# A change to a kernel

A Trainium2 kernel in raw Bass. Each change is traced through the code before it is run; then its result is given, and at the end why.

## The inputs

From the reference program:

~~~python
D_MODEL = 1024
BATCH = 1
SEQ = 256
DEPTH = 2
N_MIXERS = 2
D_FF = 2816
HG_HEADS = 8
HG_KEY = D_MODEL // HG_HEADS
HG_VAL = D_MODEL // HG_HEADS
HG_CHUNK = 64
FOX_HEADS = 16
FOX_HEAD_DIM = D_MODEL // FOX_HEADS
Q_BLOCK = 128
N_HG_LAYERS = (DEPTH + 1) // 2
N_FOX_LAYERS = DEPTH // 2
EPS = 1e-6
MASK_VALUE = -1e30
MIN_GATE = 1e-30
N_A_LAYERS = DEPTH // 2
N_B_LAYERS = DEPTH - N_A_LAYERS
CONV_WIDTH = 3
N_HEADS = 16
N_KV_GROUPS = 4
HEADS_PER_GROUP = N_HEADS // N_KV_GROUPS
HEAD_DIM = D_MODEL // N_HEADS
N_BRANCH = 3
CMP_BLOCK = 32
CMP_STRIDE = 16
CMP_HIDDEN = 2 * HEAD_DIM
SLC_BLOCK = 64
N_SELECT = 16
WINDOW = 512
N_BUCKETS = 32
MAX_EXACT = N_BUCKETS // 2
MAX_DISTANCE = 4096
NEG = -1e30
BIG = 1e30
_drawn_inputs = setup_inputs
def setup_inputs(seed=0):
    out = dict(first_inputs(seed))
    for name, value in second_inputs(seed + 1).items():
        if name != "x":
            out[name + "_2"] = value
    return out
def setup_inputs(seed=0):
    import zlib
    import numpy as np
    out = dict(_drawn_inputs(seed))
    spreads = {}
    factors = {'fox_q_norm_g': 5.418,
     'fox_k_norm_g': 6.003,
     'ffn1_norm_2': 5.656,
     'ffn2_norm_2': 8.0,
     'attn_q_norm_2': 8.0,
     'kv_norm_2': 8.0,
     'k_norm_2': 8.0,
     'cmp_pe_k_2': 8.0,
     'cmp_pe_v_2': 27.456,
     'rel_bias_2': 4.354}
    for name, (base, spread) in spreads.items():
        noise = np.random.default_rng([zlib.crc32(name.encode()), seed]).standard_normal(out[name].shape)
        drawn = base * np.exp(spread * noise) if base else spread * noise
        out[name] = __import__('jax').numpy.asarray(drawn.astype(out[name].dtype))
    for name, factor in factors.items():
        out[name] = (out[name] * factor).astype(out[name].dtype)
    return out
~~~

## The kernel

This version passes the check below. Parts that the changes do not touch are left out, as marked.

~~~python
from contextlib import ExitStack
import numpy as np
import concourse.bass as bass
import concourse.mybir as mybir
from concourse.alu_op_type import AluOpType as ALU
ACT = mybir.ActivationFunctionType
AX = mybir.AxisListType
F32 = mybir.dt.float32
F32R = mybir.dt.float32r
I32 = mybir.dt.int32
P = 128
D = 1024
KT = D // P
T = 256
NT = T // P
# ... lines 16 to 23 left out
FOX_HEADS = NSA_HEADS = 16
# ... lines 25 to 29 left out
N_BUCKETS, MAX_EXACT, MAX_DISTANCE = 32, 16, 4096
REL_ROWS = N_BUCKETS + 1
REL_W = 512
# ... lines 33 to 47 left out
class Counter:
    def __init__(self, prog, name, step=1):
        self.prog, self.step, self.n = prog, step, 0
        self.sem = prog.stack.enter_context(prog.nc.semaphore(name))
        self.name = name
        prog.counters.append(self)
    def mark(self, ins):
        ins.then_inc(self.sem, self.step)
        self.n += 1
        return Point(self, self.n, self.prog.loop)
class Engine:
    def __init__(self, prog, eng, name):
        self.prog, self.queue, self.done = prog, eng, Counter(prog, "done_" + name)
        self.met, self.pending = {}, {}
    def mark(self, ins):
        return self.done.mark(ins)
    def wait(self, *points, fixed=False):
        cur = self.prog.loop
        for p in points:
            if p is None:
                continue
            c, k = p.counter, p.k
            if p.loop is not None and p.loop is not cur:
                k += (p.loop.n - 1) * p.loop.per.get(c.name, 0)
            moves = cur is not None and not fixed and cur.per.get(c.name, 0) > 0
            if not moves and self.met.get(c.name, 0) >= k:
                continue
            before = self.pending.get(c)
            assert before is None or before[0] == moves, c.name
            self.pending[c] = (moves, max(k, before[1] if before else 0))
    def flush(self):
        return self.eng
    @property
    def eng(self):
        cur = self.prog.loop
        for c, (moves, k) in self.pending.items():
            if moves:
                self.queue.wait_ge(c.sem, (cur.var * cur.per[c.name] + k) * c.step)
            else:
                self.queue.wait_ge(c.sem, k * c.step)
                self.met[c.name] = k
        self.pending = {}
        return self.queue
class Program:
    def __init__(self, nc, stack):
        self.nc, self.stack, self.loop, self.counters = nc, stack, None, []
        self.pe = Engine(self, nc.tensor, "pe")
        self.act = Engine(self, nc.scalar, "act")
        self.dve = Engine(self, nc.vector, "dve")
        self.sp = Engine(self, nc.sync, "sp")
        self.pool = Engine(self, nc.gpsimd, "pool")
    def repeat(self, n, per, body):
        et = mybir.EngineType
        start = {c.name: c.n for c in self.counters}
        self.loop = Loop(n, per)
        with self.nc.Fori(0, n, engines=(et.Activation, et.PE, et.DVE, et.SP)) as i:
            self.loop.var = i
            body(i)
        for c in self.counters:
            grown = c.n - start[c.name]
            assert grown == per.get(c.name, 0), (c.name, grown)
            c.n += (n - 1) * grown
        self.loop = None
class Kernel:
    def __init__(self, nc, stack, t):
        self.nc, self.stack, self.t = nc, stack, t
        g = self.g = Program(nc, stack)
        self.pe, self.act, self.dve, self.sp, self.pool = g.pe, g.act, g.dve, g.sp, g.pool
        sb = self.sb
        self.x = sb("x_tok", [P, NT, D])
        self.xt_hi = sb("xt_hi", [P, KT, T], F32R)
        self.xt_lo = sb("xt_lo", [P, KT, T], F32R)
        self.xg = sb("xt_full", [P, 2, CW])
        self.raw = sb("raw_in", [P, 2, KT // 2, CW])
        self.raw_out = sb("raw_out", [P, FC // P, D])
        self.w_hi = sb("w_hi", [P, 2, KT, CW], F32R)
        self.w_lo = sb("w_lo", [P, 2, KT, CW], F32R)
        self.wo_hi = sb("wo_hi", [P, FC // P, D], F32R)
        self.wo_lo = sb("wo_lo", [P, FC // P, D], F32R)
        self.silu = sb("silu", [P, NT, FC])
        self.h = sb("h_tok", [P, NT, FC])
        self.ht_hi = sb("ht_hi", [P, FC // P * NT, P], F32R)
        self.ht_lo = sb("ht_lo", [P, FC // P * NT, P], F32R)
        self.ident = sb("ident", [P, P])
        self.gains = sb("gains", [P, G_ROWS])
        self.rstd = sb("rstd", [P, NT])
        self.diag = sb("diag", [P, NT, P])
        self.sq_junk = sb("sq_junk", [P, CW])
        self.hn = sb("row_sums", [P, NT, 8])
        self.masks = sb("masks", [P, 8, P], I32)
        self.rowmask = sb("rowmask", [P, NT])
        self.og = sb("hg_gain", [P, P])[:]
        self.lbs = sb("lower_bound", [P, 2, KT])
        self.arena = sb("arena", [P, ARENA])
        self.small = sb("small", [P, 2, 5, 16])
        self.bank = [self.ps(f"bank{t}", [P, CW]) for t in range(2)]
        self.acc = [self.ps(f"acc{i}", [P, CW]) for i in range(4)]
        self.tr = [self.ps(f"tr{i}", [P, CW]) for i in range(2)]
# ... lines 146 to 151 stand in the diff
        self.split_lo = [None, None, None]
        self.used = [None, None]
        self.w_ready = [[None, None], [None, None]]
        self.used_out = None
        self.par = 0
        self.bank_free = [None, None]
        self.acc_free = [None] * 4
        self.tr_free = [None, None]
        self.queue = []
        self.tasks = []
        self.splits = []
        self.fill = None
        self.x_ready, self.x_half = [None, None], [[None, None], [None, None]]
    def sb(self, name, shape, dt=F32):
        return self.stack.enter_context(self.nc.sbuf_tensor(name, shape, dt))
    def ps(self, name, shape):
        return self.stack.enter_context(self.nc.psum_tensor(name, shape, F32))
    def area(self, at, *shape, parts=P):
        n = int(np.prod(shape))
        assert at + n <= ARENA
        v = self.arena[0:parts, at:at + n]
        if len(shape) == 2:
            v = v.rearrange("p (a b) -> p a b", a=shape[0])
        elif len(shape) == 3:
            v = v.rearrange("p (a b c) -> p a b c", a=shape[0], b=shape[1])
        elif len(shape) == 4:
            v = v.rearrange("p (a b c d) -> p a b c d", a=shape[0], b=shape[1], c=shape[2])
        return v
    def a(self, out, src, func, *after, **kw):
        self.act.wait(*after)
        return self.act.mark(self.act.eng.activation(out, src, func, **kw))
    def tt(self, out, x, y, op, *after):
        self.dve.wait(*after)
        return self.dve.mark(self.dve.eng.tensor_tensor(out, x, y, op))
    def ts(self, out, x, s1, s2, op0, op1, *after):
        self.dve.wait(*after)
        if op1 is None:
            return self.dve.mark(self.dve.eng.tensor_scalar(out, x, s1, None, op0))
        return self.dve.mark(self.dve.eng.tensor_scalar(out, x, s1, s2, op0, op1))
    def stt(self, out, x, s, y, op0, op1, *after):
        self.dve.wait(*after)
        return self.dve.mark(self.dve.eng.scalar_tensor_tensor(out, x, s, y, op0, op1))
    def red(self, out, x, op, *after, **kw):
        self.dve.wait(*after)
        return self.dve.mark(self.dve.eng.tensor_reduce(out, x, AX.X, op, **kw))
    def mm(self, out, lhs, rhs, *after, start=True, stop=True):
        self.pe.wait(*after)
        return self.pe.mark(self.pe.eng.matmul(out, lhs, rhs, start=start, stop=stop))
    def split_piece(self, s, dst_hi, dst_lo, raw, parts, free, by_tile=False):
        act, dve, sp = self.act, self.dve, self.sp
        sp.wait(self.split_lo[s])
        for to, src in parts:
            landed = self.landed[s].mark(sp.eng.dma_start(to(raw), src))
        def split(hi, lo, r):
            act.wait(landed, free)
            self.split_hi[s] = act.mark(act.eng.activation(hi, r, ACT.Copy))
            dve.wait(self.split_hi[s])
            self.split_lo[s] = dve.mark(dve.eng.tensor_tensor(lo, r, hi.bitcast(F32), ALU.subtract))
        n = raw.shape[1]
        if by_tile:
            return [lambda k=k: split(dst_hi[:, k], dst_lo[:, k], raw[:, k]) for k in range(n)]
        split(dst_hi, dst_lo, raw)
    def prefetch(self, piece, par, parts, w=CW):
        sl = (slice(None), par, slice(piece * KT // 2, (piece + 1) * KT // 2), slice(0, w))
        self.splits = self.split_piece(piece, self.w_hi[sl], self.w_lo[sl], self.raw[:, piece, :, 0:w], parts,
                                       self.used[par], by_tile=bool(self.fill)) or []
    def prefetch_out(self, src, by_tile=False):
        return self.split_piece(2, self.wo_hi[:], self.wo_lo[:], self.raw_out[:], [(lambda r: r, src)],
                                None if by_tile else self.used_out, by_tile)
    def ffn_src(self, w_in, c):
        v = w_in.rearrange("(k p) (g n) -> p k g n", p=P, g=2)
        if not isinstance(c, int):
            c = self.sp.queue.snap(c)
        return lambda piece: [
            (lambda r, g=g: r[:, :, g * FC:(g + 1) * FC],
             v[:, piece * KT // 2:(piece + 1) * KT // 2, g, bass.ds(c * FC, FC)]) for g in range(2)]
    def mat_src(self, w, c0, wd=CW):
        v = w.rearrange("(k p) n -> p k n", p=P)
        return lambda piece: [(lambda r: r, v[:, piece * KT // 2:(piece + 1) * KT // 2, c0:c0 + wd])]
    def kv_pair_src(self, w):
# ... lines 232 to 292 left out
        for half in range(2):
# ... lines 294 to 377 left out
    def ffn(self, w_in, w_out, gain, last=False):
# ... lines 379 to 410 left out
        def second(c, start, stop):
            pe.wait(self.ht_at, self.split_lo[2])
            for t in range(NT):
                for half in range(2):
                    a = 2 * t + half
                    if start:
                        pe.wait(self.acc_free[a])
# ... lines 418 to 485 left out
        for t in range(NT):
            for half in range(2):
# ... lines 488 to 490 left out
                self.acc_free[a] = self.x_ready[t]
# ... lines 492 to 587 left out
    def fox(self):
# ... lines 589 to 606 left out
        load = lambda d, s_: self.arena_in.mark(self.act.eng.dma_start(d, s_))
        load(select, self.t["c_select"])
        load(upto, self.t["c_upto"])
        load(causal, self.t["c_causal"].rearrange("p a b -> p (a b)"))
        b_f = self.t["fox_b_f"]
        here = load(bf, bass.AP(tensor=b_f.tensor, offset=b_f.offset, ap=[[0, P], [1, FOX_HEADS]]))
# ... lines 613 to 640 left out
        def read(t, p):
            turn_todo()
            h = self.small[:, t, 3, :]
            p = self.bank_free[t] = self.tt(z[:, t], self.bank[t][:, 0:FOX_HEADS], bf, ALU.add, p, here)
# ... lines 645 to 651 left out
        def cumulate():
            pe.wait(set_at, here, *self.tr_free)
# ... lines 654 to 689 left out
        def values(i):
            h, t = steps[i]
            a = 2 * t + h // 8
            pe.wait(st["pt", i], v_at[h // 8], self.acc_free[a])
# ... lines 694 to 705 left out
        def normalise():
            self.dve.wait(st["exp", len(steps) - 1])
            inv_at = self.dve.mark(self.dve.eng.reciprocal(den, den))
            for t in range(NT):
                for half in range(2):
                    r = den[:, t, 8 * half:8 * half + 8].unsqueeze(2).to_broadcast([P, 8, DH])
                    o3 = tmp[:, t, half * CW:(half + 1) * CW].rearrange("p (h d) -> p h d", h=8)
                    scaled[t, half] = self.acc_free[2 * t + half] = self.tt(
# ... lines 714 to 757 left out
    def hgrn(self):
# ... lines 759 to 797 left out
        def scores_step(level, grp):
# ... lines 799 to 802 left out
            for tile in range(NT if level <= 7 else 1):
                a = 2 * (n % 2) + tile
                acc = self.acc[a]
                pe.wait(*ready[level, grp], self.acc_free[a])
# ... lines 807 to 832 left out
            for a, tile, p in made:
# ... lines 834 to 848 left out
                self.acc_free[a] = q
# ... lines 850 to 852 left out
        def values(grp, t):
            a = 2 * grp + t
            pe.wait(state["pt"][grp], state["half"], state["cross"][grp], self.v_at, self.acc_free[a])
# ... lines 856 to 861 left out
                    p = self.mm(o, score(2), v[:, 0, hc], start=False, stop=True)
            o_at[grp, t] = p
            p = self.a(self.sq_junk[:], self.acc[a][:], ACT.Square, p, self.sq_free, self.sq_junk_at)
            self.sq_free = self.red(sums[:, 4 * a:4 * a + 4], self.sq_junk[:].rearrange("p (h d) -> p h d", h=4),
                                    ALU.add, p, self.rms_free[0])
            square_at.append(self.sq_free)
        def roots():
            p = self.ts(ms, sums, 1.0 / P, EPS, ALU.mult, ALU.add, *square_at)
            dve.wait(p)
            p = dve.mark(dve.eng.reciprocal(sums, ms))
            self.root_at = self.a(r, sums, ACT.Sqrt, p)
        gated = {}
        def gate(grp, t):
            a = 2 * grp + t
            for h in range(4):
                hc, gc = slice(h * P, (h + 1) * P), slice((4 * grp + h) * P, (4 * grp + h + 1) * P)
                gated[t, grp] = self.stt(self.out_hg(grp, t)[:, hc], self.acc[a][:, hc], r[:, 4 * a + h:4 * a + h + 1],
                                         g[:, t, gc], ALU.mult, ALU.mult, o_at[grp, t], self.root_at, g_at[grp, t])
            self.acc_free[a] = self.rms_free[0] = gated[t, grp]
        todo = [lambda lv=lv, grp=grp: scores_step(lv, grp) for lv in range(9) for grp in range(2)]
        todo += [lambda grp=grp, t=t: values(grp, t) for grp in range(2) for t in range(NT)]
        todo.append(roots)
        slot = {"n": 0}
        def fill():
            slot["n"] += 1
            if slot["n"] % 2 and todo:
                todo.pop(0)()
        self.fill = fill
        for i in range(2):
            def read(t, p, i=i):
                self.v_at = self.bank_free[t] = self.a(v[:, t, i * CW:(i + 1) * CW], self.bank[t][:], ACT.Copy, p)
            self.chunk(read)
        g_at = {}
        for i in range(2):
            def read(t, p, i=i):
                c = g[:, t, i * CW:(i + 1) * CW].rearrange("p (h d) -> p h d", h=4)
                self.bank_free[t] = self.a(c, self.bank[t][:].rearrange("p (h d) -> p h d", h=4), ACT.Silu, p)
                g_at[i, t] = self.tt(c, c, self.og.unsqueeze(1).to_broadcast([P, 4, P]), ALU.mult,
                                     self.bank_free[t])
                if i == 1:
                    while todo:
                        todo.pop(0)()
                    if t == 0:
                        gate(0, 0)
                        gate(0, 1)
                    gate(1, t)
            self.chunk(read)
        self.fill = None
        self.xg_free = [g_at[1, 1], g_at[1, 1]]
        self.to_xt(lambda t, k: self.out_hg(k // 4, t)[:, (k % 4) * P:(k % 4 + 1) * P],
                   ready=[(gated[t, 0], gated[t, 1]) for t in range(NT)])
        self.out_projection()
    def out_hg(self, grp, t):
        return self.area(4096, 2, NT, CW)[:, grp, t]
    KV_T, KV_V, KV_CT, KV_CV, KV_CB = 0, 2048, 3072, 3136, 4160
    def kv_chunks(self):
        w = self.t["w_kv_2"]
        return [(self.kv_pair_src(w), CW)] + [(self.mat_src(w, c * CW), CW) for c in (1, 2)]
    def kv_areas(self):
        class Areas:
            pass
        a = Areas()
        a.kt = self.area(self.KV_T, 2, GROUPS, T)
        a.vv = self.area(self.KV_V, 2, NT, GROUPS * DH)
        a.kct = self.area(self.KV_CT, GROUPS, NB_CMP)
        a.vcb = self.area(self.KV_CV, 2, CW)
        a.cb = self.area(self.KV_CB, NT, NSA_HEADS, NB_CMP)
        a.w1 = self.area(4672, CMP_BLOCK, P)
        a.kv0 = self.area(8768, GROUPS, T)
        a.blk = [self.area(9792, GROUPS, T), self.area(10816, GROUPS, T)]
        a.dup = self.area(11840, 2, GROUPS, 2, DH)
        a.w2 = self.area(12864, 2, DH)
        a.hid = self.area(12992, 2, GROUPS * NC_CMP + 4)
        a.kc = self.area(13120, GROUPS, 2, DH)
        a.vc = self.area(13632, GROUPS, DH)
        a.relb = self.area(13888, NSA_HEADS)
        return a
    def kv_prepare(self):
        t_, a = self.t, self.kv_areas()
        pe, act, pool = self.pe, self.act, self.pool
# ... lines 942 to 954 stand in the diff
        set_at = pool.mark(pool.eng.memset(kct, 0.0))
        self.kv_here, self.kv_set = here, set_at
        rb = relb[0:REL_ROWS]
        rows = self.area(8768, REL_W)
        n = NSA_HEADS * REL_W
        scr = self.bias_rows = self.nc.dram_tensor("bias_rows", (P, NSA_HEADS, REL_W), F32, kind="Internal").ap()
        def by_distance():
            p = self.mm(self.acc[0][0:NSA_HEADS, :], rb, oh[0:REL_ROWS, 1], here, set_at, self.acc_free[0])
            p = self.acc_free[0] = self.a(rows[0:NSA_HEADS], self.acc[0][0:NSA_HEADS, :], ACT.Copy, p)
            act.wait(p)
            r_ap = rows[0:NSA_HEADS].unsqueeze(1).to_broadcast([NSA_HEADS, P, REL_W])
            self.bias_wrote = self.scratch.mark(act.eng.dma_start(scr.rearrange("c h w -> h c w"), r_ap))
        def by_block(t, half):
            pe.wait(here, set_at, self.acc_free[1])
            for b in range(8 * half, 8 * half + 8):
                first = T + t * P - CMP_STRIDE * b - (CMP_BLOCK - 1) if b < NC_CMP else 0
                o = self.acc[1][:].rearrange("p (t h n) -> p t n h", t=NT, h=NSA_HEADS)[:, t, b]
                self.bias_done = self.mm(o, oh[0:REL_ROWS, 0, first:first + P], rb)
# ... lines 973 to 979 stand in the diff
        w2, hid, kc, vc = a.w2, a.hid, a.kc, a.vc
        pe, act, dve, pool = self.pe, self.act, self.dve, self.pool
        here, set_at, wrote, bias_done = self.kv_here, self.kv_set, self.bias_wrote, self.bias_done
        self.to_xt(self.x_tile, gain=G_KV, normed=True)
        def read0(t, p):
            self.kv0_at = self.bank_free[t] = self.a(
                kv0[:, 2 * t:2 * t + 2], self.bank[t][:].rearrange("p (f n) -> p f n", f=2), ACT.Copy, p, wrote)
        self.chunk(read0, feature_major=True)
        blk_at = []
        for j in range(2):
            pe_col = self.gains[:, G_PE + 16 * j:G_PE + 16 * j + 16].unsqueeze(1).to_broadcast(
                [P, GROUPS * T // 16, 16])
            blk_at.append(self.tt(blk[j].rearrange("p g (n j) -> p (g n) j", j=16),
                                  kv0.rearrange("p g (n j) -> p (g n) j", j=16), pe_col, ALU.add,
                                  self.kv0_at, bias_done))
        todo = []
        def branch(br):
            def read(t, p):
                while todo:
                    todo.pop(0)()
                self.dve.wait(self.dup_free[t], bias_done)
                self.v_pts.append(self.a(vv[:, br, t], self.bank[t][:, GROUPS * DH:CW], ACT.Copy, p))
                n = self.normed_heads(t, p, dup[:, t], dup=2, width=GROUPS * DH)
                def later():
                    self.k_pts.append(self.turn_heads(
                        t, lambda j: dup[:, t, j].rearrange("p a d -> p (a d)"),
                        kt[:, br, :, t * P:(t + 1) * P], G_KN + 1 + br, n))
                    self.dup_free[t] = self.turned_at
                todo.append(later)
            return read
        self.dup_free, self.v_pts, self.k_pts = [None, None], [], []
        for br in range(2):
            self.chunk(branch(br))
# ... lines 1013 to 1019 stand in the diff
                p = self.mm(o.rearrange("p (g n) -> p g n", g=GROUPS), w1[rows_, j],
                            b[rows_, :, n0:n0 + NC_CMP, j % 16], start=(j == 0), stop=(j == CMP_BLOCK - 1))
            at["hidden", kv] = p
        def gelu():
            for kv in range(2):
                at["hid", kv] = self.acc_free[2 + kv] = self.a(
                    hid[:, kv, 0:GROUPS * NC_CMP], self.acc[2 + kv][:, 0:GROUPS * NC_CMP], ACT.Gelu_apprx_tanh,
                    at["hidden", kv])
            tb = self.area(4672, NSA_HEADS, T)
            scr = self.bias_rows
            act.wait(at["hid", 1], wrote)
            src = bass.AP(tensor=scr.tensor, offset=scr.offset + P - 1,
                          ap=[[NSA_HEADS * REL_W - 1, P], [REL_W, NSA_HEADS], [1, T]])
            self.tb_at = self.scratch.mark(act.eng.dma_start(tb, src))
        n = NC_CMP
        out = self.acc[0]
        def outputs():
            pe.wait(at["hid", 0], at["hid", 1], self.acc_free[0])
            for kv in range(2):
                for g in range(GROUPS):
                    i = kv * GROUPS + g
                    p = self.mm(out[0:NC_CMP, i * DH:(i + 1) * DH], hid[:, kv, g * NC_CMP:(g + 1) * NC_CMP],
                                w2[:, kv])
            ss, ms, r = (self.small[0:n, 0, j, 0:GROUPS] for j in range(3))
            k3 = out[0:n, 0:GROUPS * DH].rearrange("p (g d) -> p g d", g=GROUPS)
            sq = self.sq_junk[0:n, 0:GROUPS * DH].rearrange("p (g d) -> p g d", g=GROUPS)
            vc_at = self.a(vc[0:n], out[0:n, GROUPS * DH:CW].rearrange("p (g d) -> p g d", g=GROUPS), ACT.Copy, p)
            q = self.a(sq, k3, ACT.Square, p, self.sq_free, self.sq_junk_at)
            q = self.red(ss, sq, ALU.add, q, self.rms_free[0])
            self.sq_free = q
            q = self.ts(ms, ss, 1.0 / DH, EPS, ALU.mult, ALU.add, q)
            dve.wait(q)
            q = dve.mark(dve.eng.reciprocal(ss, ms))
            q = self.a(r, ss, ACT.Sqrt, q)
            for j in range(2):
                q = self.tt(kc[0:n, :, j], k3, r.unsqueeze(2).to_broadcast([n, GROUPS, DH]), ALU.mult, q, p)
            self.rms_free[0] = self.acc_free[0] = at["kc"] = q
            act.wait(vc_at, set_at)
            for h in range(NSA_HEADS):
                row, col = (h % 8) * NB_CMP, (h % 8) * DH
                self.vcb_at = self.arena_in.mark(act.eng.dma_start(
                    vcb[row:row + n, h // 8, col:col + DH], vc[0:n, h * GROUPS // NSA_HEADS]))
        def turn_keys():
            pe.wait(at["kc"], self.tr_free[0])
            for g in range(GROUPS):
                ins = pe.eng.transpose(self.tr[0][:, g * NB_CMP:g * NB_CMP + n],
                                       kc[0:n, g].rearrange("p a d -> p (a d)"), self.ident[0:n, 0:n])
            p = pe.mark(ins)
            self.tr_free[0] = self.kct_at = self.a(
                kct[:, :, 0:n], self.tr[0][:, 0:GROUPS * NB_CMP].rearrange("p (g n) -> p g n", g=GROUPS)[:, :, 0:n],
                ACT.Copy, p, set_at, scale=self.gains[:, G_KN:G_KN + 1])
        nothing = lambda: None
        at = {}
        self.tasks = todo + [lambda kv=kv, q=q: hidden(kv, q) for kv in range(2) for q in range(4)] + [
            nothing, gelu, nothing, nothing, outputs, nothing, nothing, nothing, nothing, turn_keys]
    def nsa_chunks(self):
        w = self.t["attn_w_q_2"][0]
        return ([(self.mat_src(w, 0), CW), (self.mat_src(w, D, 3 * NSA_HEADS), 3 * NSA_HEADS), (self.mat_src(w, CW), CW)]
                + [(self.mat_src(self.t["attn_w_o_2"][0], c * CW), CW) for c in range(D // CW)])
    def nsa(self):
        H = NSA_HEADS
        assert T // 64 <= 16 and T <= 512
        kt = self.area(self.KV_T, 2, GROUPS, T)
        vv = self.area(self.KV_V, 2, NT, GROUPS * DH)
        kct = self.area(self.KV_CT, GROUPS, NB_CMP)
        vcb = self.area(self.KV_CV, 2, CW)
        cb = self.area(self.KV_CB, NT, H, NB_CMP)
        tb = self.area(4672, H, T)
        qt = self.area(8768, KT, T)
        tmp = self.area(10816, NT, D)
        s_buf = self.area(12864, 2, 2, T)
        gates = self.area(13888, NT, H, 3)
        nm, den = self.area(13984, NT, 2, H), self.area(14048, NT, 2, H)
        coef = self.area(14112, NT, 2, H)
        cpt = self.area(14176, P)
        pt = self.xg
        pe, act, dve = self.pe, self.act, self.dve
        self.to_xt(self.x_tile, gain=G_MIX + 8, normed=True)
        g_at = self.ts(self.gains[:, G_NSAQ:G_NSAQ + 1], self.gains[:, G_NSAQ:G_NSAQ + 1], DH ** -0.5, None,
                       ALU.mult, None)
# ... lines 1100 to 1128 left out
        def cmp_scores(t, half):
            sc = cmp_views(t)[0]
            for odd in range(2):
                pe.wait(self.acc_free[odd], *q_pts[half], self.kct_at)
# ... lines 1133 to 1138 left out
                self.acc_free[odd] = cmp_at[t] = self.tt(
# ... lines 1140 to 1158 left out
        def cmp_values(t, half):
            pe.wait(self.vcb_at, self.acc_free[0])
            self.cmp_pv = p = self.mm(self.acc[0][:], cpt, vcb[:, half], cmp_at[t])
            self.acc_free[0] = o_at[t, half] = self.a(
# ... lines 1163 to 1196 left out
        def values(i):
# ... lines 1198 to 1200 left out
            pe.wait(st["pt", i], self.acc_free[a], *self.v_pts)
# ... lines 1202 to 1207 left out
            if i % 4 == 3:
# ... lines 1209 to 1216 left out
                self.acc_free[a] = q
# ... lines 1218 to 1227 left out
        def mixed(half):
            a, s_, g_, u, v_ = cmp_scores, cmp_softmax, cmp_gates, cmp_turn, cmp_values
            parts = [[(a, 0), (a, 1)], [(s_, 0), (s_, 1)], [(g_, 0), (g_, 1)], [(u, 0)], [(v_, 0), (u, 1)], [(v_, 1)]]
# ... lines 1231 to 1250 left out
    def begin(self, stages):
# ... lines 1252 to 1261 left out
        def load(dst, src):
            return put.mark(act.eng.dma_start(dst, src))
        load(self.ident[:], t["c_ident"])
        flat = lambda a: a.rearrange("a (k n) -> (a k) n", n=P)
        load(rows[0:48, 0, :], t["norm_g"].rearrange("a b (k n) -> (a b k) n", n=P))
        load(rows[48:64, 0, :], flat(t["ffn1_norm_2"]))
        load(rows[64:80, 0, :], flat(t["mix_norm_2"]))
        load(rows[80:96, 0, :], flat(t["ffn2_norm_2"]))
        load(rows[96:104, 0, :], t["kv_norm_2"].rearrange("(k n) -> k n", n=P))
        load(rows[104:128, 0, :], t["conv_w_2"].rearrange("a b (k n) -> (a b k) n", n=P))
        load(rows[0:8, 1, :], flat(t["hg_lb_logits"]))
        for half in range(2):
            c = slice(half * DH, (half + 1) * DH)
            load(rows[8:9, 1, c], t["fox_q_norm_g"])
            load(rows[9:10, 1, c], t["fox_k_norm_g"])
            load(rows[10:11, 1, c], t["attn_q_norm_2"])
            load(rows[11:14, 1, c], t["k_norm_2"])
        load(rows[14:46, 1, 0:DH], t["cmp_pe_k_2"])
        load(rows[14:46, 1, DH:P], t["cmp_pe_v_2"])
        load(self.masks[:], t["c_masks"])
        load(self.rowmask[:], t["c_rowmask"])
        og = t["hg_out_norm_g"]
        load(self.og, bass.AP(tensor=og.tensor, offset=og.offset, ap=[[0, P], [1, P]]))
        last = load(self.x[:], x)
# ... lines 1286 to 1322 left out
    MIXER_CHUNKS = {"conv": conv_chunks, "hgrn": hgrn_chunks, "fox": fox_chunks, "kv": kv_chunks,
                    "nsa": nsa_chunks}
    MIXERS = {"conv": conv, "hgrn": hgrn, "fox": fox, "kv": kv, "nsa": nsa}
    def run(self, stages):
        self.queue = [c for s in stages for c in self.chunks_of(s)]
        self.begin(stages)
        for s, following in zip(stages, stages[1:] + [None]):
            if s[0] == "ffn":
                if following == ("kv",):
# ... lines 1332 to 1337 left out
def rel_tables():
    n = np.arange(T)
    nf = np.maximum(n, 1).astype(np.float32)
    large = MAX_EXACT + (np.log(nf / np.float32(MAX_EXACT)) / np.float32(np.log(MAX_DISTANCE / MAX_EXACT))
                         * np.float32(N_BUCKETS - MAX_EXACT)).astype(np.int32)
    bucket = np.where(n < MAX_EXACT, n, np.minimum(large, N_BUCKETS - 1))
    tables = np.zeros((2, REL_ROWS, REL_W), np.float32)
    for which, rel in enumerate((np.arange(REL_W) - T, T - 1 - np.arange(REL_W))):
        row = np.where(rel < 0, N_BUCKETS, bucket[np.clip(rel, 0, T - 1)])
        tables[which, row, np.arange(REL_W)] = 1.0
    return tables
def constants():
# ... lines 1350 to 1362 left out
    return {
# ... lines 1364 to 1368 left out
        "c_rel": rel_tables(),
# ... lines 1370 to 1377 left out
def all_stages(t):
    f_in, f_out = t["ffn_w_in"], t["ffn_w_out"]
    i1, o1, i2, o2 = t["ffn1_w_in_2"], t["ffn1_w_out_2"], t["ffn2_w_in_2"], t["ffn2_w_out_2"]
    return [
# ... lines 1382 to 1390 left out
        ("kv",),
# ... lines 1392 to 1395 left out
NAMES = [
# ... lines 1397 to 1400 left out
    "k_norm_2", "cmp_pe_k_2", "cmp_pe_v_2", "cmp_w1_k_2", "cmp_w2_k_2", "cmp_w1_v_2", "cmp_w2_v_2",
    "rel_bias_2",
# ... lines 1403 to 1415 left out
~~~

## The check

Each version is built for the chip and then run in the instruction-level simulator with its race detector on. The run must end, and the outputs must be finite and agree with the reference within bounds. A version can fail by a data race, a semaphore race, a deadlock, NaN or inf, wrong values, a read of memory that it has not written, or a refusal by the build. The simulator fills memory that was never written with NaN and refuses most reads of bytes that still belong to an earlier tile.

## Change 1, to the kernel above

~~~diff
--- before.py
+++ after.py
@@ -146,6 +146,7 @@
         self.landed = [Counter(g, f"landed_{n}", 16) for n in ("a", "b", "out")]
         self.consts_in = Counter(g, "consts_in", 16)
         self.arena_in = Counter(g, "arena_in", 16)
+        self.rel_in = Counter(g, "rel_in", 16)
         self.scratch = Counter(g, "scratch", 16)
         self.stored = Counter(g, "stored", 16)
         self.split_hi = [None, None, None]
@@ -942,13 +943,14 @@
         kct, vcb, cb, w1, w2, relb = a.kct, a.vcb, a.cb, a.w1, a.w2, a.relb
         act.wait(*self.x_ready)
         load = lambda d, s_: self.arena_in.mark(act.eng.dma_start(d, s_))
+        load_rel = lambda d, s_: self.rel_in.mark(act.eng.dma_start(d, s_))
+        load_rel(relb[0:N_BUCKETS], t_["rel_bias_2"])
+        oh = self.area(9792, 2, REL_W)
+        here = load_rel(oh[0:REL_ROWS], t_["c_rel"].rearrange("a r w -> r a w"))
         load(w1[0:DH], t_["cmp_w1_k_2"].rearrange("(j d) h -> d j h", d=DH))
         load(w1[DH:P], t_["cmp_w1_v_2"].rearrange("(j d) h -> d j h", d=DH))
         load(w2[:, 0], t_["cmp_w2_k_2"])
-        load(w2[:, 1], t_["cmp_w2_v_2"])
-        load(relb[0:N_BUCKETS], t_["rel_bias_2"])
-        oh = self.area(9792, 2, REL_W)
-        here = load(oh[0:REL_ROWS], t_["c_rel"].rearrange("a r w -> r a w"))
+        self.w_cmp_at = load(w2[:, 1], t_["cmp_w2_v_2"])
         pool.wait(*self.x_ready)
         pool.wait(pool.mark(pool.eng.memset(relb[N_BUCKETS:REL_ROWS], NEG)))
         pool.wait(pool.mark(pool.eng.memset(vcb, 0.0)))
@@ -973,7 +975,7 @@
         def keep():
             self.acc_free[1] = self.cb_at = self.a(
                 cb, self.acc[1][:].rearrange("p (t h n) -> p t h n", t=NT, h=NSA_HEADS), ACT.Copy, self.bias_done)
-        return [by_distance] + [lambda t=t, half=half: by_block(t, half) for t in range(NT) for half in range(2)] + [keep]
+        return [lambda: None] * 8 + [by_distance] + [lambda t=t, half=half: by_block(t, half) for t in range(NT) for half in range(2)] + [keep]
     def kv(self):
         a = self.kv_areas()
         kt, vv, kct, vcb, w1, kv0, blk, dup = a.kt, a.vv, a.kct, a.vcb, a.w1, a.kv0, a.blk, a.dup
@@ -1013,7 +1015,7 @@
         def hidden(kv, q):
             rows_ = slice(kv * DH, (kv + 1) * DH)
             o = self.acc[2 + kv][:, 0:GROUPS * NC_CMP]
-            pe.wait(*blk_at, here, self.acc_free[2 + kv])
+            pe.wait(*blk_at, self.w_cmp_at, self.acc_free[2 + kv])
             for j in range(8 * q, 8 * q + 8):
                 b = blk[j // 16].rearrange("p g (n j) -> p g n j", j=16)
                 n0 = j // 16
~~~

### Trace

1. Hunks in order.
   - A new counter `rel_in`, step 16: one more semaphore.
   - `kv_prepare`: the `relb` and `oh` loads move to the front of the ACT queue and count on `rel_in`. `here` becomes `rel_in` 2. The four `w1`/`w2` loads stay on `arena_in`, and their last point is `self.w_cmp_at`.
   - The returned task list gains eight empty tasks at its head; `by_distance` (acc[0]), `by_block` (acc[1]) and `keep` follow.
   - `hidden` waits `self.w_cmp_at` in place of `here`.

2. Semaphore values on `rel_in`. The loads are `relb[0:N_BUCKETS]` (k=1) and `oh[0:REL_ROWS]` (k=2), so the wait is 32. The Trainium skill states that two DMAs sharing a semaphore may interleave their sixteen increments, and that only the full count proves landing. 32 is the total of everything ever marked on this counter, so both tables have landed when it passes. No third increment exists.

3. Semaphore values on `arena_in`. With base B from earlier mixers, the four loads make B+4, and `w_cmp_at` waits 16(B+4). Could a later increment satisfy it early? The next `arena_in` marks in the printed kv code are the sixteen `vcb` loads in `outputs`. They follow `act.wait(vc_at, set_at)`; `vc_at` reads acc[0] after matmuls that wait `at["hid", ...]`, which follows `hidden` on PE, which passed `w_cmp_at`. The increments are therefore ordered after the wait.

4. Who still needs the weights? `w1` is read only in `hidden`, behind `self.w_cmp_at`. `w2` is read in `outputs` on the same PE queue after that wait, and `w_cmp_at` counts all four loads. The `tb` DMA overwrites 4672..8768 (`w1`), but after `act.wait(at["hid", 1], wrote)`, which follows all `w1` readers. The name `self.w_cmp_at` is set when `kv_prepare` runs, which also sets `kv_here`, needed by `kv` already.

5. Who still needs the tables? `by_distance` waits `here, set_at`, and so does `by_block`. Row 32 of `relb` comes from the Pool memset, while the DMA writes rows 0..31: disjoint partitions. Pool waits that memset's mark, then that of `vcb`, before `kct`'s memset gives `set_at`. All 33 rows are covered.

6. Space reuse. `oh` takes 9792..10816, the same words as `blk[0]`. The `blk` writes carry `bias_done`, the last PE read of `oh`. `rows` at 8768..9280 lies under `kv0`; `read0` waits `wrote`, the DMA completion of `by_distance`. Both remain. The moved loads still follow `act.wait(*self.x_ready)`, so the earlier arena tenants are guarded as before; order among six disjoint destinations does not matter.

7. Does the eight-task delay push acc[0] and acc[1] work into the FFN's own accumulation there? `second` waits `self.acc_free[a]` as recorded when it is emitted, so a later `by_block` could overwrite a live sum, or `kv` could find no `bias_wrote`. The code consuming tasks is left out. The list now has 8+1+4+1 = 14 entries, with `keep` fourteenth.

8. A printed comparison helps. `kv` leaves one deferred key turn, then eight `hidden`, then nothing, gelu, nothing, nothing, `outputs`: that puts `outputs`, on acc[0], at position 14, and `turn_keys` at 19. So the task mechanism takes at least that length in the stage after `kv`, with accumulator work at the same depth. Whether the stage before `kv` offers equal slots is not printed; nothing shown says it has fewer.

9. Within the list, order is kept. `by_block` waits `acc_free[1]`; the four calls fill acc[1]; `keep` reads after `bias_done` and sets `acc_free[1]`. `by_distance` sets `acc_free[0]` after its copy. These updates are made at emission, so a later `second` or `hidden` sees them. The empty tasks emit no instruction.

10. In loops, `repeat` asserts growth against `per`; `rel_in` is marked only by the two loads in `kv_prepare`, and `load` marks `arena_in` beside them, so no new kind of growth arises. One more semaphore fits in the 256 on the core, of which some are reserved.

11. Weighing: every moved wait has a matching point. The riskiest access is `hidden`'s read of `w1`, closed by `pe.wait(*blk_at, self.w_cmp_at, ...)`. The unseen slot count is the remaining doubt, softened by the equal depth of `outputs`. The forecast is a pass.

Verdict before the run: it passes the check (chance of passing: 82 in 100).

### Result

The version passed the check.

## Why change 1 passed

A near version failed with a semaphore race:

~~~text
SemaphoreRace: PE (I-8589) waits for semaphore $109 arena_in >= 96, which can be met by Activation (I-8456) (incremented it to 80), Activation (I-8457) (incremented it to 96) and also by Activation (I-8460) (incremented it to 144), Activation (I-8461) (incremented it to 160): on hardware the wait may pass after either.
~~~

From that version to this one:

~~~diff
--- before.py
+++ after.py
@@ -147,4 +147,5 @@
         self.consts_in = Counter(g, "consts_in", 16)
         self.arena_in = Counter(g, "arena_in", 16)
+        self.rel_in = Counter(g, "rel_in", 16)
         self.scratch = Counter(g, "scratch", 16)
         self.stored = Counter(g, "stored", 16)
@@ -943,7 +944,8 @@
         act.wait(*self.x_ready)
         load = lambda d, s_: self.arena_in.mark(act.eng.dma_start(d, s_))
-        load(relb[0:N_BUCKETS], t_["rel_bias_2"])
+        load_rel = lambda d, s_: self.rel_in.mark(act.eng.dma_start(d, s_))
+        load_rel(relb[0:N_BUCKETS], t_["rel_bias_2"])
         oh = self.area(9792, 2, REL_W)
-        here = load(oh[0:REL_ROWS], t_["c_rel"].rearrange("a r w -> r a w"))
+        here = load_rel(oh[0:REL_ROWS], t_["c_rel"].rearrange("a r w -> r a w"))
         load(w1[0:DH], t_["cmp_w1_k_2"].rearrange("(j d) h -> d j h", d=DH))
         load(w1[DH:P], t_["cmp_w1_v_2"].rearrange("(j d) h -> d j h", d=DH))
~~~

The fragile place is `here`. Before the change the `oh` load was the last of the six that `kv_prepare` puts on `arena_in`, so waiting for it meant waiting for the full count. The change puts the two table loads first, with the four `w1`/`w2` loads still to be issued behind them. On one counter, `here` would then be a partial count.

The near version did that. Its message has PE waiting for `arena_in >= 96`. Values 80 and 96 are the fifth and sixth marks, so four came earlier, which fits the four loads in `fox`. These two are `relb` and `oh`; 144 and 160 are marks nine and ten, the two `w2` loads. The wait is likely the one on `here` in `by_distance`. The Trainium skill's DMA page gives the rule: up to 16 engines post their increments separately, so a later DMA's early increments can fill an earlier one's count.

`load_rel = lambda d, s_: self.rel_in.mark(act.eng.dma_start(d, s_))` prevents it: 2 × 16 = 32 is everything `rel_in` receives. With the tables gone, `self.w_cmp_at` is mark eight of `arena_in`, 128. It too is the full count then, because the `vcb` loads follow `act.wait(vc_at, set_at)`, behind the matmuls that follow that wait on PE. The chip was not run.

The trace in hindsight. The forecast was right. Steps 2 and 3 decided it: 32 is all of `rel_in`, and with B = 4 from the message, 16(B+4) = 128 is all of `arena_in` until the `vcb` loads. One remark in step 9 is false: `hidden` does not see the updates of `acc_free[0]` and `acc_free[1]`, because it waits `self.acc_free[2 + kv]` and writes acc[2] and acc[3]; in the `kv` tasks it is `outputs` that waits `self.acc_free[0]`. The forecast did not depend on it. Steps 7 and 8 rested on left-out lines: whether the stage before `kv` takes all 14 tasks, and whether the later start disturbs live sums in acc[0] or acc[1]. Step 8 argued by likeness from `outputs` at position 14, which is a guess about another stage. The pass settles both for these inputs in the simulator.

To carry over. When DMA loads on one counter are reordered so that a wait targets a load that is no longer last, check whether the later loads' increments are ordered after that wait or after the increments it counts; if neither, the count needs a semaphore of its own or such an order, or the wait has to take the full count of all the loads.
